# A change to a kernel

A Trainium2 kernel in Tile. Each change is traced through the code before it is run; then its result is given, and at the end why.

## The inputs

From the reference program:

~~~python
D_MODEL = 1024
BATCH = 1
SEQ = 256
DEPTH = 2
CTX_LEN = 256
GRID_W = 64
M_WIDTH = D_MODEL // 2
M_HEAD_DIM = 128
M_HEADS = M_WIDTH // M_HEAD_DIM
N_WIDTH = D_MODEL - M_WIDTH
N_HEAD_DIM = 64
N_HEADS = N_WIDTH // N_HEAD_DIM
MIX_WIDTH = M_WIDTH + N_WIDTH
G_COLS = 4 * M_HEADS
Q_COLS = 2 * M_WIDTH + N_WIDTH
KV_COLS = 2 * M_WIDTH + G_COLS + 2 * N_WIDTH
N_IN = Q_COLS + KV_COLS
CONV_WIDTH = 3
CHUNK = 128
WIN_H = 8
WIN_W = 16
ROPE_AXIS_DIM = M_HEAD_DIM // 2
ROPE_BASE = 10000.0
N_EXPERTS = 16
N_GROUPS = 4
EXPERTS_PER_GROUP = N_EXPERTS // N_GROUPS
TOP_K = 2
MOE_D_FF = 512
NORM_EPS = 1e-6
F_BIAS_LO = 3.0
F_BIAS_HI = 6.0
kernel_name = "hybrid_mlstm_natten_grouped_moe_dit"
_drawn_inputs = setup_inputs
def setup_inputs(seed: int = 0) -> dict:
    key = jax.random.key(seed)
    ks = jax.random.split(key, 24)
    f32 = jnp.float32
    def nrm(k, shape, s):
        return jax.random.normal(k, shape, f32) * s
    gate_base = jnp.concatenate([jnp.zeros((M_HEADS,), f32), jnp.linspace(F_BIAS_LO, F_BIAS_HI, M_HEADS),
                                 jnp.zeros((M_HEADS,), f32), jnp.linspace(F_BIAS_LO, F_BIAS_HI, M_HEADS)])
    return {
        "x": nrm(ks[0], (BATCH, SEQ, D_MODEL), 1.0),
        "c": nrm(ks[1], (BATCH, D_MODEL), 1.0),
        "ctx": nrm(ks[2], (BATCH, CTX_LEN, D_MODEL), 1.0),
        "c_ctx": nrm(ks[3], (D_MODEL,), 1.0),
        "ada_w": nrm(ks[4], (DEPTH, D_MODEL, 6 * D_MODEL), 0.5 * D_MODEL ** -0.5),
        "ada_b": nrm(ks[5], (DEPTH, 6 * D_MODEL), 0.02),
        "norm1_w": 1.0 + nrm(ks[6], (DEPTH, D_MODEL), 0.02),
        "w_in": nrm(ks[7], (DEPTH, D_MODEL, N_IN), D_MODEL ** -0.5),
        "conv_w": nrm(ks[8], (DEPTH, CONV_WIDTH, 2 * M_WIDTH), CONV_WIDTH ** -0.5),
        "conv_b": nrm(ks[9], (DEPTH, 2 * M_WIDTH), 0.02),
        "gate_b": gate_base[None, :] + nrm(ks[10], (DEPTH, G_COLS), 0.1),
        "mnorm_w": 1.0 + nrm(ks[11], (DEPTH, M_WIDTH), 0.02),
        "rpb": nrm(ks[12], (DEPTH, N_HEADS, 2 * WIN_H - 1, 2 * WIN_W - 1), 0.1),
        "w_out": nrm(ks[13], (DEPTH, MIX_WIDTH, D_MODEL), MIX_WIDTH ** -0.5),
        "norm2_w": 1.0 + nrm(ks[14], (DEPTH, D_MODEL), 0.02),
        "router_w": nrm(ks[15], (D_MODEL, N_EXPERTS), D_MODEL ** -0.5),
        "router_b": nrm(ks[16], (N_EXPERTS,), 0.01),
        "exp_w1": nrm(ks[17], (DEPTH, N_EXPERTS, D_MODEL, MOE_D_FF), D_MODEL ** -0.5),
        "exp_w3": nrm(ks[18], (DEPTH, N_EXPERTS, D_MODEL, MOE_D_FF), D_MODEL ** -0.5),
        "exp_w2": nrm(ks[19], (DEPTH, N_EXPERTS, MOE_D_FF, D_MODEL), MOE_D_FF ** -0.5),
        "final_norm_w": 1.0 + nrm(ks[20], (D_MODEL,), 0.02),
    }
def setup_inputs(seed=0):
    import zlib
    import numpy as np
    out = dict(_drawn_inputs(seed))
    spreads = {}
    factors = {'norm1_w': 8.0, 'conv_b': 44.52, 'mnorm_w': 5.593, 'rpb': 8.0, 'final_norm_w': 8.817}
    for name, (base, spread) in spreads.items():
        noise = np.random.default_rng([zlib.crc32(name.encode()), seed]).standard_normal(out[name].shape)
        drawn = base * np.exp(spread * noise) if base else spread * noise
        out[name] = jnp.asarray(drawn.astype(out[name].dtype))
    for name, factor in factors.items():
        out[name] = (out[name] * factor).astype(out[name].dtype)
    return out
~~~

## The kernel

This version passes the check below. Parts that the changes do not touch are left out, as marked.

~~~python
import itertools
from contextlib import ExitStack
import numpy as np
import concourse.bass as bass
import concourse.tile as tile
from concourse import mybir
from concourse.bass import ds
F32 = mybir.dt.float32
F32R = mybir.dt.float32r
BF = mybir.dt.bfloat16
I32 = mybir.dt.int32
AF = mybir.ActivationFunctionType
# ... lines 13 to 17 left out
D = 1024
KT = D // P
# ... lines 20 to 24 left out
NE = 16
# ... lines 26 to 31 left out
B = 64
# ... lines 33 to 82 left out
class Kernel:
# ... lines 84 to 120 left out
        slots = self.work.tile([P, 512], F32, name="slots_f", tag="t2", bufs=T2)[:, :P]
        nc.gpsimd.iota(slots, pattern=[[1, P]], base=0, channel_multiplier=0,
                       allow_small_or_imprecise_dtypes=True)
        self.slots = p.tile([P, P], F32, name="slots")
# ... lines 125 to 147 left out
        t = pool.tile([P, 4, 512], F32, name="raw").rearrange("p a b -> p (a b)")
        (queue or self.nc.sync).dma_start(t, src)
        return t.rearrange("p (k n) -> p k n", n=n)
    def split(self, raw, k, n=2):
        pool = self.hilos[self.nhilo % len(self.hilos)]
        self.nhilo += 1
        hi = pool.tile([P, 2, 512], F32R, name="whi")
        lo = pool.tile([P, 2, 512], F32R, name="wlo")
# ... lines 156 to 158 left out
    def ps(self, dt=F32):
        return self.psum.tile([P, 512], dt, name="ps")
# ... lines 161 to 172 left out
    def ada_chunk(self, acc, raws, i, first, last):
        parts = [raw[:, k] for raw in raws for k in range(raw.shape[1])]
        for k in range(KT):
            q = k % 4
            self.nc.tensor.matmul(acc[q * 32:(q + 1) * 32], self.svec[:, k, 30 - 2 * i:62 - 2 * i], parts[k],
                                  start=first and k < 4, stop=last and k >= 4,
                                  tile_position=(0, 32 * q), skip_group_check=True)
    def ada_norm1(self, l, out, raws):
# ... lines 181 to 186 left out
        S = self.pers.tile([P, KT, 2], F32, name=f"n1S{l}")
        A = self.pers.tile([P, KT, 2], F32, name=f"n1A{l}")
# ... lines 189 to 214 left out
        acc = self.ps()
# ... lines 216 to 221 left out
        nc.vector.tensor_tensor(part, acc, b, op=ALU.add)
        ps = acc
# ... lines 224 to 228 left out
        ps = self.ps()
# ... lines 230 to 232 left out
    def rstd(self, src, n, width, name):
        nc = self.nc
        ss = self.work.tile([P, 16], F32, name="ss" + name)
# ... lines 236 to 242 left out
    def rstd_row(self, g):
        nc = self.nc
        ss = self.work.tile([P, 4], F32, name="n2q", bufs=4)
# ... lines 246 to 271 left out
    def norm1_mod(self, l, k, r_, src):
        nc = self.nc
        A, S = self.ada_out[l]
# ... lines 275 to 287 left out
        acc = None
# ... lines 289 to 304 left out
        acc = None
# ... lines 306 to 322 left out
        w = v8(self.raw.tile([P, 4, 512], F32, name="raw"))
        nc.sync.dma_start(w, self.a["w_gates"][l])
        yield True
        hi = v8(self.hilo.tile([P, 2, 512], F32R, name="whi"))
        lo = v8(self.hilo.tile([P, 2, 512], F32R, name="wlo"))
        nc.scalar.copy(hi, w)
        nc.vector.tensor_tensor(lo, w, hi.bitcast(F32), op=ALU.subtract)
        ps = self.ps()
# ... lines 331 to 337 left out
    def conv(self, l, accs, dst, ctx, k_side):
        nc, w = self.nc, self.work
        g0 = 0 if ctx else 1
        Y = []
        for i, ps in enumerate(accs):
# ... lines 343 to 369 left out
    def gates(self, l, got):
        nc, w, m = self.nc, self.work, self.mix
        ps = got[0]
        gb = w.tile([64, 2], F32, name="gb")
        nc.gpsimd.dma_start(gb, self.a["gate_cols"][l])
        I = w.tile([P, 512], F32, name="gI", tag="t2", bufs=T2)[:64]
# ... lines 376 to 385 left out
        I, Fr = I[:R], Fr[:R]
# ... lines 387 to 403 left out
        mm = m.tile([R, 8], F32, name="gm")
# ... lines 405 to 423 left out
        at = w.tile([P, 512], F32, name="gat", tag="t2", bufs=T2)[:64]
# ... lines 425 to 450 left out
        self.G = NM, WI, enm, wold
    def mlstm_head(self, h, lat_only):
# ... lines 453 to 455 left out
        tiles = (2, 3) if lat_only else (0, 1, 2, 3)
# ... lines 457 to 459 left out
        for d in range(2):
# ... lines 461 to 470 left out
            wt = w.tile([P, 4, 1], F32, name="wtok", bufs=4)
# ... lines 472 to 483 left out
        for g in range(4):
            s = slice(g * P, (g + 1) * P)
            if g in tiles:
                nc.tensor.matmul(pqk[:, s], self.kT[:, h, s], self.qT[:, h, s], start=True, stop=True,
                                 skip_group_check=True)
# ... lines 489 to 497 left out
        for d in range(2):
            dh = d * 4 + h
            pu = self.ps()
            for c in range(3):
                g = ORDER[d][c]
                nc.tensor.matmul(pu[:, c * 129:c * 129 + 129], KW[d][:, g], self.vt[:, g, h], start=True, stop=True,
                                 skip_group_check=True)
# ... lines 505 to 511 left out
        for d in range(2):
            for half in ((1,) if lat_only else (0, 1)):
                po = self.ps()
                for gi in range(2):
# ... lines 516 to 520 left out
                    if c:
                        nc.tensor.matmul(o, WB[d][:, s], CS[d][:, c - 1], start=False, stop=True,
                                         skip_group_check=True)
# ... lines 524 to 539 left out
    def attention(self, l, tiles, done):
# ... lines 541 to 543 left out
        def scores(g, i):
# ... lines 545 to 548 left out
            if lat and i % 2 == 0:
                self.B = w.tile([P, 64, 4, 4], F32, name="rpbt", tag="t4", bufs=T4)
# ... lines 551 to 562 left out
            for j in range(2):
                h, S = 2 * i + j, psS[j]
                if lat:
                    bias = self.mixn.tile([P, 4, 64], F32, name="nbias", bufs=2)
                    nc.gpsimd.tensor_tensor(bias, self.B[:, ::-1, :, h % 4].rearrange("p c r -> p r c"), self.winmask,
# ... lines 568 to 571 left out
                nc.vector.tensor_reduce(mx, S[:, :n], axis=AX.X, op=ALU.max, negate=True)
# ... lines 573 to 576 left out
        def turn(g, i, ps):
            nk = 4 if g >= 2 else 2
            n = nk * P
            out = []
            for j, p in enumerate(ps):
                pT = self.ps()
                for k in range(nk):
                    nc.tensor.transpose(pT[:, k * P:(k + 1) * P], p[:, k * P:(k + 1) * P], self.ident)
                t = self.att.tile([P, 512], F32, name="prT")
                (nc.vector.tensor_copy if j and i % 2 else nc.scalar.copy)(t[:, :n], pT[:, :n])
                out.append(t)
            return out
        def values(g, i, ts):
# ... lines 590 to 593 left out
            for k in range(nk):
                for j in range(2):
                    h, o = 2 * i + j, slice(64 * j, 64 * j + 64)
                    nc.tensor.matmul(pO[o, i * P:(i + 1) * P], self.nv[:, k, h * 64:(h + 1) * 64],
                                     ts[j][:, k * P:(k + 1) * P], start=k == 0, stop=k == nk - 1,
                                     tile_position=(0, 64 * j), skip_group_check=True)
            if i == 3:
# ... lines 601 to 603 left out
                for h in range(8):
                    o = 64 * (h % 2)
                    nc.tensor.matmul(pR[o:o + 64, h // 2 * P:h // 2 * P + P], bcast(rs[:, h:h + 1], [P, 64]), self.ident,
                                     start=True, stop=True, tile_position=(0, o), skip_group_check=True)
                done(g, pO, pR)
        ps, ts = {}, {}
        for u in range(len(units) + 2):
            if u < len(units):
                ps[u] = scores(*units[u])
            if u >= 2:
                values(*units[u - 2], ts.pop(u - 2))
            if 0 <= u - 1 < len(units):
                ts[u - 1] = turn(*units[u - 1], ps.pop(u - 1))
            yield True
    def transposed(self, src, dst_hi, dst_lo, s, full=None):
        nc = self.nc
        n = src.shape[1] // P
        for kg in range(0, n, 4):
# ... lines 622 to 626 left out
            nc.scalar.copy(dst_hi[:, kg:kg + m, s], p3)
            nc.vector.tensor_tensor(dst_lo[:, kg:kg + m, s], p3, dst_hi[:, kg:kg + m, s].bitcast(F32),
                                    op=ALU.subtract)
    def mixer(self, l):
        nc, tc, a = self.nc, self.tc, self.a
        last = l == DEPTH - 1
        tiles = (2, 3) if last else (0, 1, 2, 3)
        tok = slice(256, 512) if last else slice(0, 512)
        mp = lambda n, side=None: tc.tile_pool(name=f"{n}{l}", bufs=1, side=side, reuse_waits="tile")
        with mp("mixA") as m:
            hh = m.tile([P, KT, 512], F32R, name="hh")
            hl = m.tile([P, KT, 512], F32R, name="hl")
# ... lines 639 to 649 left out
            with tc.tile_pool(name=f"rawF{l}", bufs=2, reuse_waits="tile") as rawF, \
# ... lines 651 to 653 left out
                with ExitStack() as held:
                    for i in (self.yread, *self.lat_done) if l else ():
                        held.enter_context(tc.issue_after(i.ins))
                    self.mixer_front(l, got, pg, st, tok)
            self.raws, self.hilos = [self.raw], [self.hilo]
            with mp("mixN") as mn:
# ... lines 660 to 669 left out
                def ev_nq(acc):
                    for i, ps in enumerate(acc):
                        nc.scalar.activation(self.nqT[:, i, tok], ps[:, tok], AF.Copy, scale=0.125)
                def ev_nk(acc):
                    for i, ps in enumerate(acc):
                        nc.vector.tensor_copy(self.nkT[:, i], ps)
                fill = chain(self.proj_T(st, tok, ev_nq), self.proj_T(st, slice(0, 512), ev_nk),
                             self.proj_tok(st, range(4), lambda g, ps: nc.scalar.copy(self.nv[:, g], ps)))
# ... lines 678 to 696 left out
                def mo():
# ... lines 698 to 704 left out
                    mt.extend((m.tile([P, KT, 512], F32R, name="hh"), m.tile([P, KT, 512], F32R, name="hl")))
# ... lines 706 to 708 left out
                def natt_done(g, pO, pR):
                    s = slice(g * P, (g + 1) * P)
                    r = self.work.tile([P, 512], F32, name="nrs", tag="t2", bufs=T2)
                    nc.scalar.copy(r, pR)
# ... lines 713 to 715 left out
                    nc.scalar.copy(mt[0][:, 4:8, s], t3)
# ... lines 717 to 731 left out
    def mixer_front(self, l, got, pg, st, tok):
# ... lines 733 to 750 left out
        v = self.proj_tok(st, range(4), lambda g, ps: nc.scalar.copy(
            self.vt[:, g, :, 0:128], ps.rearrange("p (h e) -> p h e", h=4)))
        if l == 0:
            def xT(k, r_):
                return (self.qT, self.kT)[k // 4][:, k % 4:k % 4 + 2, slice(0, 256) if r_ else slice(256, 512)]
            def keep(r_):
                return lambda k, p3: (nc.scalar.copy if k % 4 else nc.vector.tensor_copy)(xT(k, r_), p3)
            def mod(*ks):
                for k in ks:
# ... lines 760 to 792 left out
        else:
# ... lines 794 to 798 left out
            with self.tc.issue_after(self.modded.ins):
# ... lines 800 to 808 left out
        for i, _ in enumerate(k):
# ... lines 810 to 815 left out
        for i, _ in enumerate(v):
# ... lines 817 to 828 left out
    def out_proj(self, l, tiles, mh, ml, pool):
        nc, w = self.nc, self.a["w_out"]
        st = Stream(self, [w[l, half, q] for half in range(2) for q in range(2)])
        def mm(acc, g, k2, part):
            hi, lo = part
            s = slice(g * P, (g + 1) * P)
            for kk in range(2):
# ... lines 836 to 838 left out
                nc.tensor.matmul(acc, mh[:, k, s], lo[:, kk], start=False, stop=k == KT - 1)
        def add(half, g, acc):
            t = self.work.tile([P, 512], F32, name="ypr", tag="t2", bufs=T2)
            nc.vector.tensor_tensor(t, acc, mb[int(g < 2)], op=ALU.mult)
            x = self.X[:, g, half * 512:(half + 1) * 512]
            nc.vector.tensor_tensor(x, x, t, op=ALU.add)
        def square(half, g):
            junk = self.work.tile([P, 512], F32, name="junk2", tag="t2", bufs=T2)
            nc.scalar.activation(junk, self.X[:, g, half * 512:(half + 1) * 512], AF.Square,
# ... lines 848 to 851 left out
        def mod2(half):
            for r in kinds:
                mb[r] = pool.tile([P, 512], F32, name=f"mb{r}")
                nc.scalar.copy(mb[r], self.mod_bcast(self.mods, 2, half, r))
        acc = None
        for k2 in range(4):
            part = st.next()
            acc = acc or {g: self.ps() for g in tiles}
            for g in tiles:
                mm(acc[g], g, k2, part)
# ... lines 862 to 873 left out
        for n, g in enumerate(tiles):
            acc = self.ps()
            for k2 in range(4):
                mm(acc, g, k2, parts[k2])
# ... lines 878 to 898 left out
        if not l:
            with self.tc.issue_after(self.scored.ins):
                self.route_slots(l, 0)
        if l:
            self.acc = [[self.ps() for _ in range(2)] for _ in tiles]
            with self.tc.issue_after(self.scored.ins):
                for i, t in enumerate(tiles):
                    for h in range(2):
                        nc.tensor.matmul(self.acc[i][h], self.ident, self.X[:, t, h * 512:(h + 1) * 512], start=True,
                                         stop=False, skip_group_check=True)
# ... lines 909 to 916 left out
    def close_right(self):
        while self.right:
            self.right.pop().__exit__(None, None, None)
# ... lines 920 to 926 left out
    def norm2_cols(self, l, tiles):
        nc, m = self.nc, self.moeA
        nt = len(tiles)
# ... lines 930 to 933 left out
        self.A2 = {r: self.X[:, 0] if l else m.tile([P, D], F32, name=f"A2{r}") for r in kinds}
        self.S2 = {r: self.X[:, 1] if l else m.tile([P, D], F32, name=f"S2{r}") for r in kinds}
# ... lines 936 to 942 left out
        n2 = m.tile([P, KT], F32, name="n2w")
# ... lines 944 to 947 left out
        for b in range(4):
            nc.tensor.matmul(cols[:, b * 16:b * 16 + 16], self.mods[:, b * P:(b + 1) * P], self.modselr, start=True,
                             stop=True, skip_group_check=True)
        c3 = cols[:, :64].rearrange("p (b i) -> p b i", b=4)
        A = m.tile([P, KT, 2], F32, name="A2c")
        S = m.tile([P, KT, 2], F32, name="S2c")
        for half in range(2):
# ... lines 955 to 957 left out
            nc.vector.scalar_tensor_tensor(A[:, k], c3[:, :, 8 + i:10 + i], 1.0, bcast(n2[:, k, None], [P, 4, 2]),
                                           op0=ALU.add, op1=ALU.mult)
        self.rwA = {}
        for r in kinds:
            self.rwA[r] = m.tile([P, KT, 32], F32, name=f"rwA{r}")
            nc.vector.tensor_tensor(self.rwA[r], self.rw, bcast(A[:, :, r:r + 1], [P, KT, 32]), op=ALU.mult)
        for k in range(KT):
            q = k % 4
            nc.tensor.matmul(cols[32 * q:32 * q + 32, 64:66], self.rw[:, k], S[:, k], start=k < 4, stop=k >= 4,
                             tile_position=(0, 32 * q), skip_group_check=True)
        part = m.tile([P, 2], F32, name="rwS")
        nc.vector.tensor_copy(part, cols[:, 64:66])
        for r in range(2):
            nc.tensor.matmul(cols[:, 128 + r * NE:128 + (r + 1) * NE], bcast(part[:, r:r + 1], [P, P]),
                             self.selrow[:, :NE], start=True, stop=True, skip_group_check=True)
        self.rbS = m.tile([P, 2, NE], F32, name="rbS")
        nc.vector.tensor_copy(self.rbS, cols[:, 128:128 + 2 * NE].rearrange("p (r e) -> p r e", r=2))
    def norm2_mods(self, r):
        nc = self.nc
        for half in range(2):
# ... lines 978 to 980 left out
            nc.scalar.copy(self.S2[r][:, s], self.mod_bcast(self.mods, 3, half, r))
    def norm2_turn(self, g, kg):
        nc = self.nc
        pt = self.ps()
        for j in range(4):
            k = kg * 4 + j
            nc.tensor.transpose(pt[:, j * P:(j + 1) * P], self.X[:, g, k * P:(k + 1) * P], self.ident)
        hT = self.work.tile([P, 4, P], F32, name="h2T", tag="t2", bufs=T2)
        self.turned = (nc.scalar.copy if kg else nc.vector.tensor_copy)(hT, pt.rearrange("p (k t) -> p k t", k=4))
        self.h2T[g, kg] = hT
    def norm2_logits(self, l, g, kg):
# ... lines 992 to 996 left out
        for q in range(4):
            nc.tensor.matmul(pl[32 * q:32 * q + 32, :P], self.rwA[r][:, kg * 4 + q], self.h2T[g, kg][:, q], start=kg == 0,
                             stop=kg == 1, tile_position=(0, 32 * q), skip_group_check=True)
# ... lines 1000 to 1005 left out
        self.scored = nc.tensor.matmul(pl[:, P:P + NE], part, self.selrow[:, :NE], start=True, stop=True,
                                       skip_group_check=True)
# ... lines 1008 to 1016 left out
    def norm2_rows(self, l, g, parts=True):
# ... lines 1018 to 1020 left out
        for half in range(2):
            s = slice(half * 512, (half + 1) * 512)
            nc.vector.scalar_tensor_tensor(h2[:, s], self.X[:, g, s], self.r2[:, g:g + 1], self.A2[r][:, s],
                                           op0=ALU.mult, op1=ALU.mult)
            (nc.vector if half or g == 3 else nc.gpsimd).tensor_tensor(h2[:, s], h2[:, s], self.S2[r][:, s], op=ALU.add)
        if l:
            nc.scalar.copy(self.h2h[:, i], h2)
# ... lines 1028 to 1031 left out
    def norm2_parts(self, g):
        with self.tc.issue_after(self.chosen.ins) if g == 3 else ExitStack():
# ... lines 1034 to 1049 left out
    def load_rows(self, u):
# ... lines 1051 to 1056 left out
        for i, n in enumerate(("whi", "wlo")):
# ... lines 1058 to 1067 left out
    def take(self, n):
        self.prefetch(n)
        u, self.loaded = self.loaded[:n], self.loaded[n:]
        return u
    def moe(self, l):
        nc, tc, a = self.nc, self.tc, self.a
        tiles = (2, 3) if l else (0, 1, 2, 3)
        nt = len(tiles)
        with tc.tile_pool(name=f"moe{l}", bufs=1, reuse_waits="tile") as m, \
                tc.tile_pool(name=f"moe2{l}", bufs=2, reuse_waits="tile") as m2, \
                tc.tile_pool(name=f"raw{l}", bufs=RAW2[l], reuse_waits="tile") as raw2, \
                ExitStack() as rest:
# ... lines 1080 to 1084 left out
            else:
                hilo2 = rest.enter_context(tc.tile_pool(name=f"hilo{l}", bufs=HILO2, reuse_waits="tile"))
# ... lines 1087 to 1090 left out
            with tc.issue_after(self.scored.ins):
# ... lines 1092 to 1095 left out
            def mod5():
                for r in ((0,) if l else (1, 0)):
                    self.mb5[r] = self.X[:, 0] if l else self.moeA.tile([P, D], F32, name="S20" if r else "S21")
                    for half in range(2):
                        nc.scalar.copy(self.mb5[r][:, half * 512:(half + 1) * 512],
# ... lines 1101 to 1103 left out
            else:
                self.experts(l, nt, R, self.hd, self.yd, mod5)
                self.raws = [self.raw]
                with tc.issue_after(self.yread.ins):
# ... lines 1108 to 1123 left out
    def route_tiles(self, l, i):
        nc, V, R, n = self.nc, self.nc.vector, self.R, 2
# ... lines 1126 to 1132 left out
        V.tensor_reduce(mx, self.logits[:, w], axis=AX.X, op=ALU.max, negate=True)
# ... lines 1134 to 1143 left out
        V.tensor_reduce(gs, pr, axis=AX.X, op=ALU.max)
        V.tensor_reduce(gm, gs, axis=AX.X, op=ALU.max)
# ... lines 1146 to 1148 left out
        V.tensor_reduce(k1, key[:, :, 0:4], axis=AX.X, op=ALU.max)
# ... lines 1150 to 1153 left out
        for k in range(2):
            V.tensor_reduce(c0, sel, axis=AX.X, op=ALU.max)
            for j in each:
                V.scalar_tensor_tensor(key[:, j], sel[:, j], c0[:, j:j + 1], self.rank16, op0=ALU.is_equal, op1=ALU.mult)
            V.tensor_reduce(c1, key, axis=AX.X, op=ALU.max)
# ... lines 1159 to 1162 left out
        if not l:
            for j in range(i, i + n):
                nc.scalar.mul(R["val"][:, j, :, 0], O[:, j], self.tokp[:, j:j + 1])
                nc.scalar.copy(R["val"][:, j, 1, 1], O[:, j, 1])
        G = nc.gpsimd
        both, wt = t("both", [2, NE]), t("wt", [2])
        with self.tc.issue_after(self.chosen.ins):
            for j in each:
                G.tensor_tensor(both[:, j], O[:, i + j], bcast(sc[:, j, None, :], [P, 2, NE]), op=ALU.mult)
                nc.scalar.activation(R["gw"][:, i + j], both[:, j], AF.Copy, accum_out=wt[:, j, 0:1])
            V.reciprocal(wt[:, :, 1], wt[:, :, 0])
            for j in each:
                nc.scalar.mul(R["gw"][:, i + j], both[:, j], wt[:, j, 1:2])
                if l:
                    G.tensor_tensor(R["gate"][:, i + j], R["gw"][:, i + j, 0], R["gw"][:, i + j, 1], op=ALU.add)
    def route_slots(self, l, i):
        V, R, n = self.nc.vector, self.R, 2
# ... lines 1180 to 1185 left out
        else:
# ... lines 1187 to 1189 left out
            V.tensor_reduce(R["slot"][:, w], both, axis=AX.X, op=ALU.add)
            for j in range(n):
                self.slotted(i + j)
    def earlier(self, i, pp):
        nc, R = self.nc, self.R
        for j in range(i + 1):
            nc.tensor.matmul(pp, self.tri if j == i else self.onesb, R["ind"][:, j], start=j == 0,
                             stop=j == i, skip_group_check=True)
# ... lines 1198 to 1204 left out
    def dispatch(self, tag=""):
        nc, m, R = self.nc, self.m, self.R
        V, nt = nc.vector, R["nt"]
        pd, pw = self.ps(), self.ps()
        each = [(i, c) for i in range(nt) for c in range(2)]
        for i, c in each:
            self.routed_mm = nc.tensor.matmul(pd[:, 0:2 * NE], R["oh"][:, i, c],
                                              R["val"][:, i, c].rearrange("p f e -> p (f e)"), start=(i, c) == each[0],
                                              stop=(i, c) == each[-1], skip_group_check=True)
# ... lines 1214 to 1220 left out
        for i, c in each:
            nc.tensor.matmul(pw[:, 0:NE], R["oh"][:, i, c].bitcast(F32), R["gw"][:, i, c], start=(i, c) == each[0],
                             stop=(i, c) == each[-1], skip_group_check=True)
# ... lines 1224 to 1226 left out
    def count(self):
        R, V = self.R, self.nc.vector
# ... lines 1229 to 1233 left out
        V.tensor_reduce(cm, pp, axis=AX.X, op=ALU.max)
# ... lines 1235 to 1243 left out
    def expert_in(self, x, acc):
        nc = self.nc
        acc.extend((self.ps(), self.ps()))
        for h in range(2):
            w13 = self.take(2)
            for q in range(2):
                for i, ps in enumerate(acc):
                    hi, lo = self.split(w13[i], q * 2)
                    for kk in range(2):
# ... lines 1253 to 1256 left out
                        nc.tensor.matmul(ps, xh, lo[:, kk], start=False, stop=k == KT - 1)
                self.aside()
            yield True
    def expert_act(self, acc, gate, n=1):
# ... lines 1261 to 1270 left out
    def expert_out(self, aT, py, start, stop):
        nc = self.nc
        ah, al = aT
        w2 = self.take(2)
# ... lines 1275 to 1283 left out
    def aside(self):
        if self.side and next(self.side[0], None) is None:
            self.side.pop(0)
    def pipeline(self, x_of, gate_of, done, per, between=None):
# ... lines 1288 to 1294 left out
        for e in range(NE):
            if e + 1 < NE:
                begin(e + 1)
            aT = self.expert_act(accs[e], gate_of(e), 1 if e + 1 < NE else 2)
# ... lines 1299 to 1302 left out
            self.expert_out(aT, py, e % per == 0, e % per == per - 1)
# ... lines 1304 to 1307 left out
    def experts(self, l, nt, R, hd, yd, mod5):
# ... lines 1309 to 1312 left out
        for x in XG:
            nc.scalar.mul(x.rearrange("p (k s) -> p k s", k=KT), bcast(self.slots[:, None, :], [P, KT, P]), 0.0)
# ... lines 1315 to 1318 left out
        held = self.routed, self.turned
        self.count()
        with tc.issue_after(self.routed_mm.ins), tc.issue_after(self.routed.ins):
# ... lines 1322 to 1324 left out
        Y, kept, lat, halves = {}, [], {}, [slice(0, 512), slice(512, 1024)]
        def x_of(e):
            gat(e + 2)
            x = []
            for half in halves:
# ... lines 1330 to 1332 left out
        def done(e, py):
            if e == NE - 1:
                return combine(py)
            if e == NE - 2:
                return first(py)
            y = self.work.tile([P, D], F32, name="y", tag="t4", bufs=T4)
            for half in range(2):
                nc.scalar.copy(y[:, half * 512:(half + 1) * 512], py[half])
            sc = self.scatter(yd, idx[:, 1, e:e + 1], ntok, y)
            for o in scats:
                self.tc.declare_no_dep(sc.ins, o.ins, reason="other rows")
            scats.append(sc)
            if e == NE - 3:
                self.prefetch(6)
                with tc.issue_after(sc.ins):
# ... lines 1348 to 1353 left out
        def first(py):
            kept.append(modulated(py, XG[(NE + 1) % 3], XG[NE % 3]))
            for g in (2, 3):
                read(g)
                for s in halves:
                    y = Y[g][:, 0, s]
                    nc.gpsimd.tensor_tensor(y, y, Y[g][:, 1, s], op=ALU.add)
                    nc.vector.tensor_tensor(y, y, self.mb5[0][:, s], op=ALU.mult)
                    nc.vector.tensor_tensor(self.X[:, g, s], self.X[:, g, s], y, op=ALU.add)
            for g in (0, 1):
                read(g)
                for s in halves:
                    y = Y[g][:, 0, s]
                    nc.gpsimd.tensor_tensor(y, y, Y[g][:, 1, s], op=ALU.add)
        def modulated(py, t, y):
            for half, s in enumerate(halves):
                nc.vector.tensor_tensor(t[:, s], py[half], self.mb5[0][:, s], op=ALU.mult)
                nc.scalar.copy(y[:, s], py[half])
# ... lines 1372 to 1375 left out
        def between():
            for g in (2, 3):
                for s in halves:
                    lat[g, s.start] = rows(self.ps(), 0, kept[0][0], g, s)
        def read(g):
            Y[g] = self.rawB.tile([P, 4, 512], F32, name="raw").rearrange("p (c h) n -> p c (h n)", c=2)
            self.yread = nc.sync.dma_start(Y[g], yd.rearrange("(c i p) d -> i p c d", c=2, p=P)[g])
        def combine(py):
            t, y = modulated(py, *(self.work.tile([P, D], F32, name=n, tag="t4", bufs=T4) for n in ("ylat", "y")))
            for g in (2, 3):
                for s in halves:
                    nc.vector.tensor_tensor(self.X[:, g, s], self.X[:, g, s], rows(lat[g, s.start], 1, t, g, s), op=ALU.add)
            self.lat_rows = [self.rstd_row(g) for g in (2, 3)]
            self.lat_done = self.squared, self.summed, self.powed
            with ExitStack() as behind:
                for i in self.lat_done:
                    behind.enter_context(tc.issue_after(i.ins))
                for g in (0, 1):
                    for s in halves:
                        z = Y[g][:, 0, s]
                        ps = rows(rows(self.ps(), 0, kept[0][1], g, s), 1, y, g, s)
                        nc.vector.tensor_tensor(z, z, ps, op=ALU.add)
                        nc.gpsimd.tensor_tensor(z, z, self.mb5[1][:, s], op=ALU.mult)
                        nc.gpsimd.tensor_tensor(self.X[:, g, s], self.X[:, g, s], z, op=ALU.add)
        with tc.issue_after(held[0].ins), tc.issue_after(held[1].ins):
            self.pipeline(x_of, lambda e: d[:, 1, e:e + 1], done, 1, between)
    def experts_blocks(self, l, nt, R, mod5):
        nc, tc, m, m2 = self.nc, self.tc, self.m, self.m2
        V, X = nc.vector, self.X
        halves = [slice(0, 512), slice(512, 1024)]
        G, W, A, Y = {}, {}, {}, {}
        slots1 = m.tile([P, 2, B], F32, name="slots1")
        V.tensor_scalar(slots1, self.slots.rearrange("p (b s) -> p b s", b=2), 1.0, None, op0=ALU.add)
        def gather(ps, n, k, oh, b, es):
            i = 0
            for src in (self.h2h, self.h2l):
                for j in range(nt):
                    nc.tensor.matmul(ps[:, n], src[:, j, k * P:(k + 1) * P],
                                     oh[:, j, b, es].rearrange("p e s -> p (e s)"), start=i == 0,
                                     stop=i == 2 * nt - 1, skip_group_check=True)
                    i += 1
        def group(g):
            oh = m2.tile([P, nt, 2, 4, B], F32R, name="goh")
            og = m2.tile([P, nt, 4, B], F32, name="gog")
            for b in range(2):
                for i in range(nt):
                    V.tensor_tensor(oh[:, i, b], bcast(slots1[:, b, None, :], [P, 4, B]),
                                    bcast(R["sg"][:, i, 4 * g:4 * g + 4, None], [P, 4, B]), op=ALU.is_equal)
            yield True
            xT = m2.tile([P, KT, 4, B], F32, name="xT")
            for k in range(0, KT, 2):
                ps = self.ps()
                for kk in range(2):
                    gather(ps, slice(kk * 256, kk * 256 + 256), k + kk, oh, 0, slice(0, 4))
                (nc.scalar.copy if k % 4 else V.tensor_copy)(xT[:, k:k + 2],
                                                             ps.rearrange("p (k e s) -> p k e s", k=2, e=4))
                yield True
            for i in range(nt):
                nc.gpsimd.tensor_tensor(og[:, i], oh[:, i, 1].bitcast(F32),
                                        bcast(R["gate"][:, i, 4 * g:4 * g + 4, None], [P, 4, B]), op=ALU.mult)
            two = lambda i, pr: oh[:, i, 0, 2 * pr:2 * pr + 2].rearrange("p e s -> p (e s)").bitcast(F32)
            ps = self.ps()
            for pr in range(2):
                for i in range(nt):
                    nc.tensor.matmul(ps[:, 4 * pr:4 * pr + 4], two(i, pr), R["gate"][:, i, 4 * g:4 * g + 4],
                                     start=i == 0, stop=i == nt - 1, skip_group_check=True)
            gate = m2.tile([P, 2, 4], F32, name="ggate")
            V.tensor_copy(gate, ps[:, 0:8].rearrange("p (r e) -> p r e", r=2))
            ps = self.ps()
            oht = m2.tile([P, 2, nt, P], F32R, name="goht")
            for pr in range(2):
                for i in range(nt):
                    j = pr * nt + i
                    nc.tensor.transpose(ps[:, j * P:(j + 1) * P], two(i, pr), self.ident)
            nc.scalar.copy(oht, ps.rearrange("p (r i t) -> p r i t", r=2, i=nt))
            G[g] = oh, og, xT, oht, gate
# ... lines 1452 to 1462 stand in the diff
            nc.scalar.activation(s[a], ps[b], AF.Silu)
            if gate is None:
                V.tensor_tensor(s[a], ps[a], s[a], op=ALU.mult)
            else:
                V.scalar_tensor_tensor(s[a], ps[a], gate[a], s[a], op0=ALU.mult, op1=ALU.mult)
            return s[a], self.ident[a, a]
        def turn(s, ident):
            pt = self.ps()
            for j in range(4):
                nc.tensor.transpose(pt[:, j * B:(j + 1) * B], s[:, j * P:(j + 1) * P], ident)
            aT = m2.tile([P, 4, B], F32, name="aT")
            nc.scalar.copy(aT, pt[:, :4 * B].rearrange("p (k s) -> p k s", k=4))
            return aT
        def outer(aT, w):
            py = self.ps()
            for k in range(4):
                pair(py, k, aT[:, k], w[4][k], w[5][k], 4)
            return py
        def rows(y, py):
            for c, s in zip((0, B), halves):
                V.tensor_tensor(y[:, s], py[c:c + B], self.mb5[0][c:c + B, s], op=ALU.mult)
        def extra(e):
            g, j = divmod(e, 4)
            oh, og = G[g][:2]
            ps = self.ps()
            for k in range(KT):
                gather(ps, slice(k * B, (k + 1) * B), k, oh, 1, slice(j, j + 1))
            x = self.work.tile([P, KT, B], F32, name="ex", tag="t2", bufs=T2)
            nc.scalar.copy(x, ps.rearrange("p (k s) -> p k s", k=KT))
            ps = self.ps()
            inner(lambda k: x[:, k], W[e], range(KT), ps)
            aT = turn(*act(ps))
            ps = self.ps()
            for i in range(nt):
                nc.tensor.transpose(ps[:B, i * P:(i + 1) * P], og[:, i, j], self.ident)
            oht = self.work.tile([P, 512], F32, name="eoht", tag="t2", bufs=T2)[:B, :nt * P]
            nc.scalar.copy(oht, ps[:B, :nt * P])
            y = self.work.tile([P, D], F32, name="y", tag="t4", bufs=T4)[:B]
            rows(y, outer(aT, W[e]))
            for i in range(nt):
                for h, s in enumerate(halves):
                    nc.tensor.matmul(acc[i][h], oht[:, i * P:(i + 1) * P], y[:, s], start=False, stop=False,
                                     skip_group_check=True)
        def combine(n, last=False):
            oht = G[n // 2][3][:, n % 2]
            for i in range(nt):
                for h, s in enumerate(halves):
                    if last:
                        nc.tensor.matmul(acc[i][h], oht[:, i].bitcast(F32), Y[n][:, s], start=False, stop=True,
                                         skip_group_check=True)
                    else:
                        for part in Y[n]:
                            nc.tensor.matmul(acc[i][h], oht[:, i], part[:, s], start=False, stop=False,
                                             skip_group_check=True)
        def parts(n):
            t = Y[n]
            yh = self.work.tile([P, D], F32R, name="gyh", tag="t4", bufs=T4)
            yl = self.work.tile([P, D], F32R, name="gyl", tag="t4", bufs=T4)
            nc.scalar.copy(yh, t)
            V.tensor_tensor(yl, t, yh.bitcast(F32), op=ALU.subtract)
            Y[n] = yh, yl
        def final(i, x):
            ss = self.work.tile([P, 4], F32, name="n2q", bufs=4)
            o = [self.work.tile([P, 512], F32, name="fin", tag="t2", bufs=T2) for _ in range(2)]
            for h, s in enumerate(halves):
                junk = self.work.tile([P, 512], F32, name="junk2", tag="t2", bufs=T2)
                nc.scalar.activation(junk, x[h], AF.Square, accum_out=ss[:, h:h + 1])
                V.tensor_tensor(o[h], x[h], X[:, 1, s], op=ALU.mult)
            V.tensor_scalar(ss[:, 2:3], ss[:, 0:1], 1.0 / D, EPS, op0=ALU.mult, op1=ALU.add)
            V.scalar_tensor_tensor(ss[:, 2:3], ss[:, 1:2], 1.0 / D, ss[:, 2:3], op0=ALU.mult, op1=ALU.add)
            nc.gpsimd.tensor_tensor(ss[:, 3:4], ss[:, 2:3], self.mhalf[:, 0:1], op=ALU.pow)
            nc.scalar.mul(o[0], o[0], ss[:, 3:4])
            V.tensor_scalar(o[1], o[1], ss[:, 3:4], None, op0=ALU.mult)
            for h, s in enumerate(halves):
                nc.sync.dma_start(self.out[i * P:(i + 1) * P, s], o[h])
        def first(e, ks):
# ... lines 1539 to 1545 stand in the diff
        first(0, range(KT))
        mod5()
        nc.gpsimd.dma_start(X[:, 1], self.row_bcast("final_norm_w", 0, D))
        value = lambda e: nc.values_load(R["cnt"][0:1, 1 + e:2 + e], engines=(ET.PE, ET.Activation, ET.DVE), min_val=0,
                                         max_val=nt * P)
# ... lines 1551 to 1559 stand in the diff
            if e % 4 == 0 and e + 4 < NE:
                self.side.append(group(e // 4 + 1))
# ... lines 1562 to 1571 stand in the diff
            py = outer(aT, W.pop(e))
            rows(Y[n][odd * B:odd * B + B], py)
            if odd and e + 1 < NE:
                parts(n)
            self.prefetch(len(self.raws) - 6)
            self.aside()
            if e + 1 < NE:
                first(e + 1, range(4, KT))
            self.aside()
        combine(n, True)
        for i in range(nt):
            final(i, acc[i])
        for i in range(nt):
            for h, s in enumerate(halves):
                (V.tensor_copy if h else nc.scalar.copy)(X[:, 2 + i, s], acc[i][h])
        v = nc.values_load(R["cnt"][0:1, 0:1], min_val=0, max_val=nt * P)
        with tc.If(v > P):
            self.overflow_rows(l, nt, R)
            for i in range(nt):
                final(i, [X[:, 2 + i, s] for s in halves])
    def add_mod5(self, y, g, half):
        nc = self.nc
        s = slice(half * 512, (half + 1) * 512)
        t = self.work.tile([P, 512], F32, name="y5", tag="t2", bufs=T2)
        nc.vector.tensor_tensor(t, y, self.mb5[int(g < 2)][:, s], op=ALU.mult)
        nc.vector.tensor_tensor(self.X[:, g, s], self.X[:, g, s], t, op=ALU.add)
    def overflow_expert(self, l, e, src, idx, ntok, gate):
        nc, m, m2, a = self.nc, self.m, self.m2, self.a
        xg = self.work.tile([P, D], F32, name="oxg", tag="t4", bufs=T4)
        nc.gpsimd.memset(xg, 0.0)
        self.gather(src, idx, ntok, xg)
        xT = self.work.tile([P, KT, P], F32, name="oxT", tag="t4", bufs=T4)
        for kg in range(2):
            pt = self.ps()
            for j in range(4):
                k = kg * 4 + j
                nc.tensor.transpose(pt[:, j * P:(j + 1) * P], xg[:, k * P:(k + 1) * P], self.ident)
            nc.vector.tensor_copy(xT[:, kg * 4:kg * 4 + 4], pt.rearrange("p (k t) -> p k t", k=4))
        hps = []
        unit = lambda u, k: a["exp_w"][l, ds(e, 1), u, :, k * 512:(k + 1) * 512].rearrange("o p f -> (o p) f")
        for n in range(2):
            ps = self.ps()
            for k in range(KT):
                wt = self.work.tile([P, 512], F32, name="ow", tag="t2", bufs=T2)
                nc.sync.dma_start(wt, unit(2 * (k // 4) + n, k % 4))
                nc.tensor.matmul(ps, xT[:, k], wt, start=k == 0, stop=k == KT - 1)
# ... lines 1618 to 1624 left out
        aT = self.work.tile([P, 4, P], F32, name="oaT", tag="t2", bufs=T2)
        nc.vector.tensor_copy(aT, pt.rearrange("p (k t) -> p k t", k=4))
        y = self.work.tile([P, D], F32, name="oy", tag="t4", bufs=T4)
        for half in range(2):
            ps = self.ps()
            for k in range(4):
                wt = self.work.tile([P, 512], F32, name="ow", tag="t2", bufs=T2)
                nc.sync.dma_start(wt, unit(4 + half, k))
                nc.tensor.matmul(ps, aT[:, k], wt, start=k == 0, stop=k == 3)
            nc.scalar.copy(y[:, half * 512:(half + 1) * 512], ps)
# ... lines 1635 to 1644 left out
                f = m.tile([P, NE, 3], F32, name="of")
# ... lines 1646 to 1656 left out
    def overflow_rows(self, l, nt, R):
        nc, tc, m, m2 = self.nc, self.tc, self.m, self.m2
        V, ntok = nc.vector, nt * P
# ... lines 1660 to 1665 left out
        slot = m.tile([P, nt, 2], F32, name="g_slot")
        val = m.tile([P, nt, 2, 3, NE], F32, name="g_val")
        for i in range(nt):
# ... lines 1669 to 1671 left out
            for c in range(2):
                O = R["O"][:, i, c]
                V.tensor_tensor(val[:, i, c, 0], O, R["sg"][:, i], op=ALU.mult)
                V.tensor_reduce(slot[:, i, c:c + 1], val[:, i, c, 0], axis=AX.X, op=ALU.add)
# ... lines 1676 to 1710 left out
    def build(self):
        nc, tc, a = self.nc, self.tc, self.a
        with tc.tile_pool(name="pers", bufs=1) as self.pers, \
                tc.tile_pool(name="raw", bufs=RAW) as self.raw, \
                tc.tile_pool(name="hilo", bufs=2) as self.hilo, \
                tc.tile_pool(name="work", bufs=2) as self.work, \
                tc.tile_pool(name="psum", bufs=8, space=PSUM) as self.psum, \
# ... lines 1718 to 1721 left out
            self.X = self.pers.tile([P, 4, D], F32, name="X")
# ... lines 1723 to 1726 left out
            for l in range(DEPTH):
                self.mixer(l)
                self.dump(f"xm{l}", self.X)
                self.moe(l)
                self.dump(f"xo{l}", self.X)
# ... lines 1732 to 1762 left out
def _layout(inputs):
# ... lines 1764 to 1769 left out
    o["ada_w"] = units(g["ada_w"]).transpose(0, 4, 1, 3, 2, 5).reshape(2, 12, 2, P, 2048).copy()
# ... lines 1771 to 1814 left out
~~~

## The check

Each version is built for the chip and then run in the instruction-level simulator with its race detector on. The run must end, and the outputs must be finite and agree with the reference within bounds. A version can fail by a data race, a semaphore race, a deadlock, NaN or inf, wrong values, a read of memory that it has not written, or a refusal by the build. The simulator fills memory that was never written with NaN and refuses most reads of bytes that still belong to an earlier tile. Tile gives a tile its slot at its first write; tiles of one tag take their slots in the order in which the code first writes them, while other ready work may be reordered; a deadlock over slots is found when the kernel is built.

## Change 1, to the kernel above

~~~diff
--- before.py
+++ after.py
@@ -1452,11 +1452,13 @@
             yield True
         def pair(o, k, x, wa, wb, n):
             for c, wt in ((0, wa), (B, wb)):
-                nc.tensor.matmul(o[c:c + B], x, wt, start=k == 0, stop=k == n - 1, tile_position=(0, c),
-                                 skip_group_check=True)
+                mm = nc.tensor.matmul(o[c:c + B], x, wt, start=k == 0, stop=k == n - 1, tile_position=(0, c),
+                                      skip_group_check=True)
+            return mm
         def inner(x, w, ks, ps, odd=0):
             for k in ks:
-                pair(ps, k, x(k), w[2 * (k // 4) + 1 - odd][k % 4], w[2 * (k // 4) + odd][k % 4], KT)
+                mm = pair(ps, k, x(k), w[2 * (k // 4) + 1 - odd][k % 4], w[2 * (k // 4) + odd][k % 4], KT)
+            return mm
         def act(ps, odd=0, gate=None):
             a, b = slice(odd * B, odd * B + B), slice(B - odd * B, 2 * B - odd * B)
             s = self.work.tile([P, 512], F32, name="s1", tag="t2", bufs=T2)
@@ -1539,7 +1541,7 @@
             if e not in A:
                 W[e], A[e] = self.take(6), self.ps()
             g, j = divmod(e, 4)
-            inner(lambda k: G[g][2][:, k, j], W[e], ks, A[e], e % 2)
+            return inner(lambda k: G[g][2][:, k, j], W[e], ks, A[e], e % 2)
         acc = self.acc
         self.count()
         run(group(0))
@@ -1551,9 +1553,9 @@
         v = value(0)
         for e in range(NE):
             n, odd = divmod(e, 2)
-            turned = act(A.pop(e), odd, G[e // 4][4][:, n % 2, e % 4:e % 4 + 1])
             with tc.If(v > B):
                 extra(e)
+            turned = act(A.pop(e), odd, G[e // 4][4][:, n % 2, e % 4:e % 4 + 1])
             self.prefetch(len(self.raws) - 2)
             if e + 1 < NE:
                 v = value(e + 1)
@@ -1562,10 +1564,13 @@
             if e + 1 < NE:
                 while (e + 1) // 4 not in G:
                     self.aside()
-                first(e + 1, range(0, 4))
-            aT = turn(*turned)
-            if not odd and e:
-                combine(n - 1)
+                begun = first(e + 1, range(0, 4))
+            with ExitStack() as behind:
+                if e + 1 < NE:
+                    behind.enter_context(tc.issue_after(begun.ins))
+                aT = turn(*turned)
+                if not odd and e:
+                    combine(n - 1)
             self.aside()
             if not odd:
                 Y[n] = self.work.tile([P, D], F32, name="yp", tag="t4", bufs=T4)
~~~

### Trace

1. Hunk by hunk, in order.
   - Hunk 1: `pair` keeps its second matmul in `mm` and returns it. `inner` returns the `mm` of its last `k`. Operands, banks and flags are unchanged.
   - Hunk 2: `first` returns what `inner` returns.
   - Hunk 3: `turned = act(A.pop(e), ...)` moves from before `with tc.If(v > B): extra(e)` to after it. It touches PSUM tile A[e] (tag `ps`), tile `s1` (tag `t2`) and the gate column of G[e // 4][4].
   - Hunk 4: the matmul from `first(e + 1, range(0, 4))` is kept as `begun`. `turn` and `combine(n - 1)` are traced under `tc.issue_after(begun.ins)` when e + 1 < NE.

2. Returned values. Could `mm` be unbound or be the wrong kind of object? `pair` loops over two entries, so `mm` is bound. `inner` is called with `range(KT)` (KT = 8), `range(0, 4)` and `range(4, KT)`, none of them empty. The form `.ins` on a matmul result already appears as `self.scored = nc.tensor.matmul(...)` followed by `tc.issue_after(self.scored.ins)`. `outer` drops the return of `pair`. `first(0, range(KT))` and `first(e + 1, range(4, KT))` drop theirs. `tc` is bound by `nc, tc, m, m2 = ...`, and `ExitStack` is imported.

3. Last trip. With e = 15, `begun` is not reassigned and still holds the value from e = 14. The `if e + 1 < NE` inside the stack keeps it unused, so the stack is empty and `turn` has no new edge. For e = 0, `begun` is set from e + 1 = 1 before its use.

4. Does anything inside the If need what `act` used to produce? `extra(e)` reads G[g][:2], W[e], `self.h2h`, `self.h2l`, `acc`, `self.ident` and `self.mb5`. It calls `act` on its own `ps` and makes its own `s1`. It reads neither `turned` nor A. W[e] is popped only at `outer(aT, W.pop(e))`, later in both versions. The register `v` tested by the If is replaced by `value(e + 1)` after both lines, so the condition still belongs to expert e.

5. Is A[e] complete and intact when the moved `act` reads it? For e = 0, `first(0, range(KT))` writes k = 0..7 before the loop. For e = 7, k = 0..3 come in trip 6 as `begun`, and k = 4..7 at the end of trip 6 through `first(e + 1, range(4, KT))`. `start=k == 0` and `stop=k == n - 1` are unchanged. The matmuls of `extra` go to other `ps` tiles and to `acc`. The Trainium skill's PSUM page says that a first matmul clears the written-bits of its whole bank over the quadrants it writes. Each `ps` tile is [P, 512] fp32, exactly one bank, so a start inside `extra` cannot clear A[e]. A[e] has no accumulation left by then anyway.

6. PSUM slots, since A[e] now lives through the If. The pool has `bufs=8`. `self.acc` for two tiles and two halves holds 4, which leaves 4. During `extra`, A[e] takes 1 and leaves 3. In `extra`, the gather `ps` is freed by the copy to `x`; the `inner` `ps` by `act`; `pt` by the copy to `aT`; the transpose `ps` by the copy to `oht`; `py` by `rows`. One is live at a time in program order. Group work traced earlier ends each of its `ps` tiles with a copy before its next yield. No A[e + 1] exists yet, because `first(e + 1, ...)` comes after. The peak is therefore 4 + 1 + 1 of 8 in program order, and each reused slot waits only on program-earlier readers.

7. PSUM after the If: A[e] is freed by the `activation` and the `scalar_tensor_tensor` in `act`. A[e + 1] is first written by `first`, then `pt`, then any group `ps` of the next `self.aside()`, then `py`. Even with A[e] still unread, A[e], A[e + 1], `pt` and `py` make 4 beside `acc`. The order of first writes matches the new edge: A[e + 1] before `pt`.

8. The `t2` slots. Previously the outer `s1` was held across `ex`, the inner `s1` and `eoht`; now it is first written after them. T2 is in a line left out, but demand inside the If falls by one. Between `act` and `turn` no printed line takes a `t2` tile: `group` uses m2 tiles only, and `first` uses raw units and PSUM. If `s1` takes a slot last used within the If, its access history orders it behind those readers.

9. Can the new edge make a cycle through weight loads? `begun` covers k = 0..3, reading only units 0 and 1 of W[e + 1]. The transposes of `turn` now wait for it, and `outer(aT, W[e])`, which frees units 4 and 5 of W[e], follows `turn`. Must those two units be freed before units 0 and 1 of the next expert load? Units 0..3 of W[e] are last read by `first(e, range(4, KT))` or by `extra(e)`, both traced before `self.prefetch(len(self.raws) - 2)`. The 2 withheld there are units 4 and 5, and `len(self.raws) - 6` after `outer` agrees: 6 taken, 2 returned. The body of `prefetch` is left out. On the printed counts, `begun` depends on loads whose slots are freed by earlier matmuls, not by `outer(e)`.

10. Can it cycle through the group tiles (bufs = 2)? At e = 3, group(1) is already in G before `first(4, ...)`. At e = 4, group(2) is appended, but (5) // 4 = 1 is already in G, so no aside runs before `combine(1)`. Group(2) wants slots of group 0, whose `goht` is last read by `combine(1)` at e = 4. At e = 7 group(2) is already in G and `begun` reads its `xT`; `combine(1)` ran three trips before. Group(3) needs group 1's `goht`, last read by `combine(3)` at e = 8. `begun` at e = 4 and e = 8 does not need the appended group. No cycle closes.

11. The `t4` tiles. `combine(n - 1)` releases `gyh` and `gyl`, now behind `begun`. Does `begun` wait for a `t4` slot? Its operands are `xT` from m2, raw units and a PSUM bank, so no. `Y[n]` is first written by `rows` after `outer`, which still follows `combine` in the trace.

12. Ordering itself. The edge is NoSync and applies to instructions on the tensor engine, all traced after `begun`, so program order satisfies it. The data waits remain: transposes on `s1` written by VectorE, `aT` by ScalarE, `acc` matmuls among themselves on one queue. No wait was removed, and bank sharing between PE and `act` on A[e] stays tracked per tile.

13. Values. `extra` adds to `acc` with start False, while `act` touches only A[e], `s1` and the gate column; swapping them changes no operand. `combine` after `begun` touches a different bank from A[e + 1]. The sums to `acc` keep their traced order.

14. Weighing. The riskiest access is the moved read of A[e] after a conditional block that takes further `ps` banks. It is closed by `bufs=8` against 4 + 1 + 1 live, and by its last write in `first(e + 1, range(4, KT))` one trip earlier. Next is the edge onto `begun`, closed by units 0 and 1 reusing slots freed before `self.prefetch(len(self.raws) - 2)`. The remaining doubt is a slot deadlock in left-out lines. The forecast is that the version passes.

Verdict before the run: it passes the check (chance of passing: 90 in 100).

### Result

The version deadlocked.

~~~text
DeadlockException: Deadlock detected!
Tile raw_9504 (needed by I-9505, InstDMACopy from kernel.py::149) is waiting for a slot of tag 'raw' (without tag= or offset=, a tile's tag is its name) of pool 'rawB1' (bufs=4); all of that tag's slots are held by raw_9283, raw_9285, raw_9287, raw_9289.
Tile raw_9558 (needed by I-9559, InstDMACopy from kernel.py::149) is waiting for a slot of tag 'raw' (without tag= or offset=, a tile's tag is its name) of pool 'raw' (bufs=3); all of that tag's slots are held by raw_9291, raw_9293, raw_9295.
Tile whi_9684 (needed by I-9685, InstDMACopy from kernel.py::1059) is waiting for a slot of tag 'whi' (without tag= or offset=, a tile's tag is its name) of pool 'hilo' (bufs=2); all of that tag's slots are held by whi_9301, whi_9305.
Tile wlo_9686 (needed by I-9687, InstDMACopy from kernel.py::1059) is waiting for a slot of tag 'wlo' (without tag= or offset=, a tile's tag is its name) of pool 'hilo' (bufs=2); all of that tag's slots are held by wlo_9303, wlo_9307.
Tile raw_9680 (needed by I-9681, InstDMACopy from kernel.py::149) is waiting for a slot of tag 'raw' (without tag= or offset=, a tile's tag is its name) of pool 'raw1' (bufs=2); all of that tag's slots are held by raw_9297, raw_9299.
Tile goh_10221 (needed by I-10223, InstTensorTensor from kernel.py::1422) is waiting for a slot of tag 'goh' (without tag= or offset=, a tile's tag is its name) of pool 'moe21' (bufs=2); all of that tag's slots are held by goh_9318, goh_9540.
Tile ps_9418 (needed by I-9417, BassTileConditionalBlock from kernel.py::1556) is waiting for a slot of tag 'ps' (without tag= or offset=, a tile's tag is its name) of pool 'psum' (bufs=8); only 5 of that tag's slots are held (by ps_9211, ps_9212, ps_9213, ps_9214, ps_9381), but this control-flow block can't start until as many are free as its body uses.
If the tiles on a line above must be live at the same time, raise bufs= for their tag or give some of them another tag.
[cut]
~~~

## Trying a fix

The `ps` line says that the block at 1556, `with tc.If(v > B)`, wants slots while five of eight are held: ps_9211 to ps_9214, likely `self.acc`, and ps_9381, likely A[e]. Three are free, and the block starts only when its body's need is free at once. Hunk 3 moved `act(A.pop(e), ...)`, the last reader of A[e], behind the block, and the block comes first in the order of first writes. Before, four were free and that sufficed, so the body needs more than three, against the one of step 6. The raw, whi, wlo and goh lines likely follow, since `extra(e)` still reads W[e] and G; the message is cut after them. A repair must free A[e] before the block. `bufs=8` already fills PSUM, so `act` has to precede the If again.

~~~diff
--- before.py
+++ after.py
@@ -1554,7 +1554,7 @@
         for e in range(NE):
             n, odd = divmod(e, 2)
+            turned = act(A.pop(e), odd, G[e // 4][4][:, n % 2, e % 4:e % 4 + 1])
             with tc.If(v > B):
                 extra(e)
-            turned = act(A.pop(e), odd, G[e // 4][4][:, n % 2, e % 4:e % 4 + 1])
             self.prefetch(len(self.raws) - 2)
             if e + 1 < NE:
~~~

With `act` ahead of the If, A[e] is released before it and only the four `acc` banks stay held, which leaves the four that sufficed in the passing kernel. `s1` is again held across the block, as there. The `begun` edge stays: it points backward in the trace, A[e + 1] is still first written before `pt`, and its weight units do not wait for `outer`. The small remaining risk is a slot cycle through that edge in left-out load code. Chance of passing: 91 in 100.

The patched version passed the check.

The run confirms that with `act` before the If no slot deadlock remains and that the kept `issue_after(begun.ins)` edge builds. Three free banks were too few in the failed build, and the four beside `acc` were enough here, so the block needs four; how the build arrives at that count is not shown. The patched version was not run on a chip. The patch cures the fault for the check. It gives up hunk 3. "A repair must free A[e] before the block" and "`act` has to precede the If again" are too strong: a body of `extra` that needs fewer banks might also do, though no run tried it.

## Why change 1 failed

The rule is the message's own, taken for this block: the control-flow block starts only when enough slots of tag `ps` are free for its body, here four. That Tile schedules an If as one discrete unit agrees with it. How the need is counted is not printed.

The moved `act` cannot slip ahead of the block to free the bank. Its `s1` has tag `t2`, and `ex`, the inner `s1` and `eoht` of `extra` are first written before it. The block therefore waits for a bank, and the bank's reader waits behind the block. Before the change, `act` stood first and released A[e], and A[e + 1] was first written only after the block.

On a chip. The build stops while the instructions are being ordered, so no program exists and nothing reaches a chip.

The trace in hindsight. Step 6 went wrong. "One is live at a time in program order" holds, but "The peak is therefore 4 + 1 + 1 of 8" was taken as all that the block needs. The step assumed that `extra` takes and returns banks one by one, as straight-line code may. "Each reused slot waits only on program-earlier readers" is false here: the block waited while A[e] held its slot, and the reader `act` is traced after the block. The calls of `self.ps()`, `turn` and `outer` in `extra` make five tiles. The loss of one free bank against the old order was the thing to question.

Step 8 saw `s1` move behind the block's `t2` tiles but weighed only the demand for `t2` slots and their reuse. It missed that this order pins A[e] until after the block. Step 14 rests on step 6's sum and places the remaining slot doubt in left-out lines, although the deciding lines are printed. Steps 9 to 11 examined the new edge, which the patched version keeps.

To carry over. When a change moves the last reader of a tile past a `tc.If` whose body uses the same tag, ask whether that reader can still be scheduled ahead of the block; its own output tag may order it behind tiles in the block. If it cannot, count the tile as held for the whole block and compare the free slots with what the block needs as a unit (here four), not with its one-at-a-time peak.
